# A change to a kernel

A Trainium2 kernel in raw Bass. Each change is traced through the code before it is run; then its result is given, and at the end why.

## The inputs

From the reference program:

~~~python
D_MODEL = 1024
BATCH = 1
SEQ = 1024
DEPTH = 1
CTX_LEN = 256
GRID_W = 64
CHUNK = 128
RET_HEADS = 4
RET_QK_DIM = 128
RET_V_DIM = 128
RET_WIDTH = RET_HEADS * RET_V_DIM
GMLP_GROUPS = 4
GMLP_GROUP_DIM = 128
GMLP_WIDTH = GMLP_GROUPS * GMLP_GROUP_DIM
MIX_WIDTH = RET_WIDTH + GMLP_WIDTH
IN_COLS = 4 * RET_WIDTH + 2 * GMLP_WIDTH
D_FF = 2816
N_MOD = 9
ROPE_BASE = 10000.0
EPS = 1e-6
kernel_name = "hybrid_retention_gmlp_macaron_dit"
_drawn_inputs = setup_inputs
def setup_inputs(seed: int = 0) -> dict:
    key = jax.random.key(seed)
    ks = jax.random.split(key, 20)
    f32 = jnp.float32
    nrm = lambda k, s, sc: jax.random.normal(k, s, f32) * sc
    base_rate = np.log(-np.log(1.0 - 2.0 ** (-5.0 - np.arange(RET_HEADS)))).astype(np.float32)
    ret_decay = jnp.asarray(base_rate)[None, None, :] + nrm(ks[12], (DEPTH, 2, RET_HEADS), 0.05)
    return {
        "x": nrm(ks[0], (BATCH, SEQ, D_MODEL), 1.0),
        "c": nrm(ks[1], (BATCH, D_MODEL), 1.0),
        "ctx": nrm(ks[2], (BATCH, CTX_LEN, D_MODEL), 1.0),
        "c_ctx": nrm(ks[3], (D_MODEL,), 1.0),
        "w_ada": nrm(ks[4], (DEPTH, D_MODEL, N_MOD * D_MODEL), 0.02),
        "b_ada": nrm(ks[5], (DEPTH, N_MOD * D_MODEL), 0.02),
        "norm_g": 1.0 + nrm(ks[6], (DEPTH, 3, D_MODEL), 0.02),
        "ffn1_w1": nrm(ks[7], (DEPTH, D_MODEL, 2 * D_FF), D_MODEL ** -0.5),
        "ffn1_w2": nrm(ks[8], (DEPTH, D_FF, D_MODEL), D_FF ** -0.5),
        "w_in": nrm(ks[9], (DEPTH, D_MODEL, IN_COLS), D_MODEL ** -0.5),
        "ret_decay": ret_decay,
        "gmlp_ws": nrm(ks[10], (DEPTH, GMLP_GROUPS, CHUNK, CHUNK), 0.5 * CHUNK ** -0.5),
        "gmlp_bs": 1.0 + nrm(ks[11], (DEPTH, GMLP_GROUPS, CHUNK), 0.02),
        "w_out": nrm(ks[13], (DEPTH, MIX_WIDTH, D_MODEL), MIX_WIDTH ** -0.5),
        "ffn2_w1": nrm(ks[14], (DEPTH, D_MODEL, 2 * D_FF), D_MODEL ** -0.5),
        "ffn2_w2": nrm(ks[15], (DEPTH, D_FF, D_MODEL), D_FF ** -0.5),
        "final_g": 1.0 + nrm(ks[16], (D_MODEL,), 0.02),
    }
def setup_inputs(seed=0):
    import zlib
    import numpy as np
    out = dict(_drawn_inputs(seed))
    spreads = {}
    factors = {}
    for name, (base, spread) in spreads.items():
        noise = np.random.default_rng([zlib.crc32(name.encode()), seed]).standard_normal(out[name].shape)
        drawn = base * np.exp(spread * noise) if base else spread * noise
        out[name] = __import__('jax').numpy.asarray(drawn.astype(out[name].dtype))
    for name, factor in factors.items():
        out[name] = (out[name] * factor).astype(out[name].dtype)
    return out
~~~

## The kernel

This version passes the check below. Parts that the changes do not touch are left out, as marked.

~~~python
from collections import namedtuple
from contextlib import ExitStack
import numpy as np
import concourse.bass as bass
from concourse import mybir
ALU = mybir.AluOpType
ACT = mybir.ActivationFunctionType
F32 = mybir.dt.float32
F32R = mybir.dt.float32r
P = 128
D = 1024
KT = D // P
SEQ, CTX = 1024, 256
# ... lines 14 to 19 left out
TB = 512
# ... lines 21 to 38 left out
BLOCKS = [(1, 0, CTX), (0, 0, TB), (0, TB, TB)]
# ... lines 40 to 42 left out
ADA_DVE = (3,)
ADA_PE = tuple(n for n in range(8) if n not in ADA_DVE)
ADA_SPLIT = (6, 7)
ADA_CTX = 20
ADA_PAIR = 14
ADA_SUMS = (5, 6, 5, 5) + (6, 5, 5, 5) * 3
ADA_FIRST_ADDS = {1: 1, 4: 2, 7: 3, 9: 4, 12: 5}
NRING = 6
ADA_PERIODS = {14 + i: ADA_CTX + i for i in range(8)}
ADA_STEPS = tuple(range(ADA_CTX + 8, N_ADA))
NM = 7
A0, B_, A1, D_ = 0, 1, 7, 6
HALF = NF // 2
STEPS = NM * HALF
NSLOT = 6
CTX_OPERANDS = 2 * NF
MAJOR = 4
SUMS = 4 * HALF
ORDER = (0, 1, 2, 3, 4, 6, 5)
Y_BANKS, Z_BANKS = (2, 3, 4, 5), (0, 1, 6, 7)
COLUMN_STEPS = ((26, 8, ADA_STEPS[:2]), (70, 24, ADA_STEPS[2:5]))
EVICT = ((0, 1), (0, 1), (0, 0), (1, 0), (1, 0), (0, 0), (1, 1))
DIRECT = (2, 3, 4, 5)
SLOT1 = (0, 1, 4, 2, 3, 5, 6)
ORDER1 = (0, 1, 6, 2, 3, 4, 5)
def mixer_fills():
    fills, late = [], []
    for i, (kind, a, p) in enumerate(MIX_UNITS):
        if kind == "ctx":
            fills.append((i, a, p, 0))
        elif kind == "out":
            fills += [(i, "out", a, 2 * p + t) for t in range(2)]
        elif a in ("v", "vg"):
            fills += [(i, a, p, j) for j in range(4)]
            if a == "v":
                if p == 0:
                    fills += [(i, "state0", d, 0) for d in range(2)]
                h = 2 * p
                head = lambda h, *names: [(i, name, h, j) for name in names for j in range(2)]
                fills += head(h, "kt", "score", "uf", "ub", "o") + head(h + 1, "kt", "score")
                fills += [(i, "ysum", h, 0)] + head(h + 1, "uf", "ub") + head(h, "yscale") + head(h + 1, "o")
                late = [[(i + 1, "ysum", h + 1, 0)], [(i + 1, "yscale", h + 1, j) for j in range(2)]]
        else:
            for n in range(4):
                t, tb = (n % 2, n // 2) if (a, p) in (("k", 0), ("u", 1)) else (n // 2, n % 2)
                fills.append((i, a, 2 * p + t, tb))
                if a == "u":
                    fills.append((i, "mixed", 2 * p + t, tb))
                if late:
                    fills += late.pop(0)
    return fills
FILLS = mixer_fills()
FILL = {(name, a, b): n for n, (_, name, a, b) in enumerate(FILLS)}
LAST_FILL = [max(n for n, f in enumerate(FILLS) if f[0] == i and f[1] in (a, kind)) for i, (kind, a, _) in enumerate(MIX_UNITS)]
FIRST_FILL = [min(n for n, f in enumerate(FILLS) if f[0] == i) for i in range(len(MIX_UNITS))]
SCALED = {p: [(1, 2 * (p - 11) + k) for k in range(2)] for p in range(11, 15)}
SCALED.update({p: [(2, 4 * (p - 16) + k) for k in range(4)] for p in (16, 17)})
TOKENS = {15: [(1, k) for k in range(4)], 16: [(1, k) for k in range(4, 8)], 17: [(2, k) for k in range(4)],
          18: [(2, k) for k in range(4, 8)]}
Block = namedtuple("Block", ("wraw wsum wh wl m p1 u2 u3 c11 c12 c22 g2 g1 fp fyd"))
def ada_sums_done(p):
    return sum(ADA_SUMS[:max(0, p + 1)])
def ada_units_done(p):
    return 8 + 2 * (ada_sums_done(p) // ADA_PAIR)
def sums_place(j):
    return ((j + 1) // 2 % 2, (j + 1) % 2) if j else (0, 0)
def sums_count(a):
    return min(a, ADA_CTX - 1) - 8 + len(ADA_DVE) + 1 + 2 * max(0, a - ADA_CTX + 1)
def latent_load_count(a):
    return 16 * (3 + (a - ADA_CTX) // 2 + 1)
def layer(nc, x, ctx, c2, ada_units, w_units, w2_units, b_ada, norm_g, final_g, decay, ws, bs, cosine, sine, consts, powers, ident, out):
    stack = ExitStack()
    spill = nc.dram_tensor("ctx_stream", (P, KT, CTX), F32, kind="Internal").ap()
    def scratch(name, n, width):
        return [nc.dram_tensor(f"{name}{f}", (n, P, width), F32, kind="Internal").ap() for f in range(2)]
    gated_dram = scratch("gated", NF, SEQ)
    first_sum_dram = scratch("first_gated_sum", HALF, TB)
    gated_sum_dram = scratch("gated_sums", HALF, 3 * TB)
    weight_sum_dram = scratch("down_weight_sums", HALF, 4 * TB)
    with stack:
# ... lines 123 to 129 stand in the diff
            top[0] += n
            return at(name, shape, dt, top[0] - n)
        HIGHS = top[0]
        HH = keep("HH", [P, KT, SEQ], F32R)
        LOWS = top[0]
        HL = keep("HL", [P, KT, SEQ], F32R)
        W = top[0]
        WR = keep("WR", [P, 2, KT, UC], F32)
        WH = keep("WH", [P, 2, KT, UC], F32R)
        WL = keep("WL", [P, 2, KT, UC], F32R)
        MODS = keep("MODS", [P, NMOD * KT, 2], F32)
        BA = keep("BA", [P, NMOD * KT, 2], F32)
        GAIN = keep("GAIN", [P, 3, KT, 2], F32)
        GATE = keep("GATE", [P, 3, KT, 2], F32)
# ... lines 144 to 150 stand in the diff
        RS = keep("RS", [P, 32], F32)
        NEGH = keep("NEGH", [P, 32], F32)
        LG = keep("LG", [P, 8], F32)
        IDX = keep("IDX", [P, Z_END], F32)
        Z = keep("Z", [P, 8, Z_END], F32)
        X = keep("X", [P, KT, SEQ], F32)
        XC = at("XC", [P, KT, CTX], F32, R - 64)
        HCH = at("HCH", [P, KT, CTX], F32R, R + 8192 - 64)
        HCL = at("HCL", [P, KT, CTX], F32R, R + 16384 - 64)
        AWP = [at(f"AWP{j}", [P, 2, KT, UC], F32, (HIGHS, LOWS)[j // 2] + 16384 * (j % 2)) for j in range(4)]
        AW = [AWP[j // 2][:, j % 2] for j in range(8)]
        AS = at("AS", [P, 2, 2, 2, UC], F32, R + 24576)
        ROWS = at("ROWS", [4, 2, UC], F32, R + 42496)
        AWL = {n: at(f"AWL{n}", [P, KT, UC], F32R, LOWS + 8192 * (n % 4)) for n in ADA_SPLIT}
# ... lines 165 to 180 stand in the diff
        MIXER, LATER = at("ACC1", [P, TB], F32, R + 65536), at("ACC2", [P, TB], F32, R + 28672)
        SQ_X, SQ_MIX, SQ_LATER = squares("SQX", 4, TB, 40960), squares("SQ1", 4, TB, 57344), squares("SQ2", 2, TB, 24576)
        NB = {(0, 0): (squares("SQ0", 2, TB, 8192), FIRST), (0, 1): (SQ_X, FIRST), (0, 2): (SQ_X, FIRST),
              (1, 0): (squares("SQ10", KT, CTX, 57344), MIXER), (1, 1): (SQ_MIX, MIXER), (1, 2): (SQ_MIX, MIXER)}
        for place in (2, 3):
            for b in (1, 2):
                NB[place, b] = (SQ_LATER, LATER)
        HF = {0: [at(f"HF0_{n}", [P, CTX], F32, R + 16384 + 1024 * n) for n in range(KT)],
              1: [at(f"HF1_{n}", [P, TB], F32, R + 69632 + 2048 * n) for n in range(4)]}
        KF = at("KF", [P, 2, SEQ], F32, R)
        QF = at("QF", [P, 2, SEQ], F32, R + 8192)
        V = at("V", [P, NCH, UC], F32, R + 16384)
        KZ = [at(f"KZ{d}", [P, NCH, P], F32, R + 24576 + 4096 * d) for d in range(2)]
        PM = at("PM", [P, NCH, P], F32, R + 32768)
        XI = at("XI", [P, 8, P], F32, R + 36864)
        RET = at("RET", [P, HEADS, SEQ], F32, R + 40960)
        KC = at("KC", [P, 2, 2, HEADS, P], F32, R + 40960)
        VC = at("VC", [P, 2, HEADS * P], F32, R + 49152)
        CST = at("CST", [P, C_END], F32, R + 53248)
        DT = at("DT", [P, 2, P], F32, R + 55872)
        COS = at("COS", [P, SEQ], F32, R + 57344)
        SIN = at("SIN", [P, SEQ], F32, R + 61440)
        V2 = at("V2", [P, NCH, UC], F32, R + 57344)
        DM = at("DM", [P, HEADS, P], F32, R + 65536)
        TMP = at("TMP", [P, 2, TB], F32, R + 69632)
        S0 = at("S0", [P, 2, HEADS, P], F32, R + 73728)
        GM = at("GM", [P, GROUPS, SEQ], F32, R)
        MIXD = at("MIXD", [P, 2, TB], F32, R + 24576)
        GU = at("GU", [P, 2, TB], F32, R + 28672)
        WST = at("WST", [P, GROUPS, P], F32, R + 32768)
        BB = at("BB", [P, GROUPS, P], F32, R + 34816)
        BST = at("BST", [P, 16, 6], F32, R + 67584)
        MV = at("MV", [P, 16, 2], F32, R + 67584 + 384)
        ST = at("ST", [P, 3, 4, P], F32, W + 8192)
        SG1 = at("SG1", [P, TB], F32, W + 14336)
        HB = [at(f"HB{q}", [P, SEQ], F32, W + o) for q, o in enumerate((16384, 24576))]
        U2 = at("U2", [P, TB], F32, W + 20480)
        U5 = at("U5", [P, TB], F32, W + 22528)
        WB = at("WB", [P, 5, TB], F32, W + 28672)
        TBF = at("TBF", [P, 3, TB], F32, W + 38912)
        AWB = at("AWB", [P, KT, UC], F32, W + 28672)
        ASB = at("ASB", [P, 2, UC], F32, W + 36864)
        WVH = at("WVH", [P, NM, 4, P], F32R, R + 49152)
        WVL = at("WVL", [P, NM, 4, P], F32R, R + 63488)
        B11, B12 = at("B11", [P, 4, TB], F32, R), at("B12", [P, 4, TB], F32, R + 8192)
        B21, B22 = at("B21", [P, 4, TB], F32, R + 16384), at("B22", [P, 4, TB], F32, R + 40960)
        V2H, V2L = at("V2H", [P, 4, TB], F32R, R + 24576), at("V2L", [P, 4, TB], F32R, R + 40960)
        V3H, V3L = at("V3H", [P, 4, TB], F32R, R), at("V3L", [P, 4, TB], F32R, R + 8192)
        V4H, V4L = at("V4H", [P, 4, TB], F32R, R + 32768), at("V4L", [P, 4, TB], F32R, R + 16384)
        RAW1 = at("RAW1", [P, KT, UC], F32, R + 32768)
        HHF, HLF = at("HHF", [P, KT, SEQ], F32, HIGHS), at("HLF", [P, KT, SEQ], F32, LOWS)
        SLOTS = []
        for j, o in enumerate((24576, 40960, 49152)):
            SLOTS.append((at(f"DRAW{j}", [P, 2, TB], F32, R + o)[:, :, :], at(f"DLOW{j}", [P, 2, TB], F32R, R + o)[:, :, :],
                          at(f"DHIGH{j}", [P, 2, TB], F32R, R + o + 4096)[:, :, :]))
        for k in (0, 2, 4):
            SLOTS.append((HLF[:, k:k + 2, TB:SEQ], HL[:, k:k + 2, TB:SEQ], HH[:, k:k + 2, TB:SEQ]))
        SQT = [HHF, HLF]
        OUT = [at(f"OUT{b}", [P, KT, TB], F32, o) for b, o in enumerate((R, R + 40960))]
        PS = [stack.enter_context(nc.psum_tensor(f"PS{b}", [P, 512], F32)) for b in range(8)]
        ST_BANK, RB_BANK = PS[6], PS[7]
        sem = lambda name: stack.enter_context(nc.semaphore(name))
        s_c = sem("c_loaded")
        s_const = sem("const_loaded")
        s_cst = sem("decay_consts_loaded")
        s_rope = sem("rope_loaded")
        s_gw = sem("gmlp_weights_loaded")
        s_x = [sem(f"x_loaded{b}") for b in range(3)]
        s_first = [sem(f"ada_loaded{j}") for j in range(8)]
        s_adv = sem("ada_sums_ready")
        s_raw = [sem(f"unit_loaded{s}") for s in range(2)]
        s_hi = sem("unit_high_done")
        s_half = sem("first_unit_low_half_done")
        s_lo = [sem(f"unit_low_done{s}") for s in range(2)]
        s_w2raw = [sem(f"ctx_down_unit_loaded{s}") for s in range(2)]
        s_cs = sem("silu_c_ready")
        s_ada = sem("ada_product_ready")
        s_awh = sem("ada_high_done")
        s_awl = sem("ada_low_done")
        s_rows = sem("ada_rows_copied")
        s_asum = sem("ada_sum_chain")
        s_as0 = sem("ada_first_product_done")
        s_col = sem("ada_columns_ready")
        s_mods = sem("mods_done")
        s_coef = sem("coefficients_ready")
# ... lines 266 to 271 left out
        s_rb = sem("norm_scale_ready")
        s_xm = sem("scaled_done")
# ... lines 274 to 349 left out
        J = {key: j for j, key in enumerate(NORMS)}
# ... lines 351 to 421 left out
        def streams(b):
            return (XCB, HCHB, HCLB) if b == 0 else (X, HH, HL)
        block = stack.enter_context(nc.Block())
        @block.sync
        def _(sp):
# ... lines 427 to 479 left out
            def feed_forward(f, at_step):
# ... lines 481 to 520 left out
                def load_step(s):
# ... lines 522 to 532 left out
                    for a, src in enumerate(step_sources(f, s)):
# ... lines 534 to 615 left out
        def _(pool):
# ... lines 617 to 640 left out
            def feed_forward(f):
# ... lines 642 to 679 left out
                if f:
                    for n, slot in enumerate(DIRECT):
# ... lines 682 to 741 left out
            for n, (i, name, a, b) in enumerate(FILLS):
# ... lines 743 to 779 left out
        def _(act):
# ... lines 781 to 832 left out
            def ctx_product_high(p):
                act.wait_ge(s_prod, p + 1)
                act.activation(PRH[:, p % 2, :], PR[:, p % 2, :], ACT.Copy).then_inc(s_rh, 1)
            high(0, 16)
            first_adds(0)
            for p in range(NF):
# ... lines 839 to 841 left out
                act.activation(PR[:, p % 2, :], PS[p % 2][:, 0:CTX], ACT.Silu).then_inc(s_silu, 1)
# ... lines 843 to 1063 left out
            for n, (i, name, a, b) in enumerate(FILLS):
# ... lines 1065 to 1110 left out
                if (name, a, b) == ("out", 1, 4):
                    act.wait_ge(BS[1].wraw, 16)
                    for n, slot in enumerate(DIRECT):
# ... lines 1114 to 1135 left out
        def _(dve):
# ... lines 1137 to 1141 left out
            link(dve.memset(ONES[:, :], 1.0))
# ... lines 1143 to 1321 left out
            def ctx_down_low(p):
# ... lines 1323 to 1326 left out
                dve.tensor_tensor(PRL[:, p % 2, :], PR[:, p % 2, :], PRH[:, p % 2, :].bitcast(F32),
                                  ALU.subtract).then_inc(s_rl, 1)
            for p in range(NF):
# ... lines 1330 to 1373 left out
                dve.tensor_tensor(PR[:, p % 2, :], PR[:, p % 2, :], PS[p % 2][:, CTX:2 * CTX], ALU.mult).then_inc(s_prod, 1)
            ctx_down_low(NF - 1)
            def feed_forward(f, at_step):
# ... lines 1377 to 1501 left out
                else:
                    dve.wait_ge(s_yb, NF)
                    dve.wait_ge(s_x[0], 32)
                    for k in range(KT):
                        xv, c = XCB[:, k, :], k % 2 * CTX
                        dve.scalar_tensor_tensor(xv, PS[2 + k // 2][:, c:c + CTX], GATE[:, 0, k, 1:2], xv,
# ... lines 1508 to 1545 left out
            def mixer_opening(s):
# ... lines 1547 to 1559 left out
                if s == 34:
                    dve.wait_ge(s_rb, J[1, 0] + 1)
                    for k in range(KT):
                        dve.tensor_tensor(XC[:, k, :], XC[:, k, :], scale_bank(1, 0)[:, 0:CTX], ALU.mult).then_inc(s_xm, 1)
# ... lines 1564 to 1643 left out
            for n, (i, name, a, b) in enumerate(FILLS):
# ... lines 1645 to 1762 left out
        def _(pe):
# ... lines 1764 to 1767 left out
            def norm_sum(place, b):
# ... lines 1769 to 1772 left out
                for c in range(n // P):
                    ins = pe.matmul(ST_BANK[:, c:c + 1], acc[:, c * P:(c + 1) * P], ONES[:, 0:1], start=True, stop=True)
                ins.then_inc(s_st, 1)
            def norm_scale(place, b):
# ... lines 1777 to 1779 left out
                earlier = [i for i, key in enumerate(NORMS[:j]) if scale_bank(*key) is bank]
# ... lines 1781 to 1793 left out
            def ctx_columns(n, j):
                pe.wait_ge(s_adv, j + 1)
                r, u = sums_place(j)
                for c in range(4):
                    t, v = c // 2, c % 2
                    ins = pe.matmul(PS[6][:, 16 + 4 * (n % 4) + c:17 + 4 * (n % 4) + c],
                                    AS[:, r, v, u, t * P:(t + 1) * P], ONES[:, 0:1], start=True, stop=True)
                ins.then_inc(s_col, 1)
            def latent_columns(a):
                _, acc, bank = latent_places(a)
                pe.wait_ge(s_adv, sums_count(a))
                for t in range(2):
                    c = 16 + 2 * (a % 8) + t
                    ins = pe.matmul(bank[:, c:c + 1], acc[:, t * P:(t + 1) * P], ONES[:, 0:1], start=True, stop=True)
# ... lines 1808 to 1850 left out
            def ctx_gate_up(p):
# ... lines 1852 to 1858 left out
                for half in range(2):
                    cols = slice(half * P, (half + 1) * P)
                    for k in range(KT):
# ... lines 1862 to 1865 left out
                        ins = mm3(bank[:, half * CTX:(half + 1) * CTX], WH[:, slot, k, cols], WL[:, slot, k, cols],
                                  HCHB[:, k, :], HCLB[:, k, :], k == 0, k == KT - 1)
                ins.then_inc(s_gu, 1)
            def ctx_down(p):
                pe.wait_ge(s_rl, 2 * p + 2)
                for d in range(KT):
                    dst = PS[2 + d // 2][:, d % 2 * CTX:(d % 2 + 1) * CTX]
                    wh, wl = (t[p % 2][:, d * P:(d + 1) * P] for t in (W2H, W2L))
                    pe.matmul(dst, wh, PRH[:, p % 2, :], start=p == 0 and d % 2 == 0, stop=False, skip_group_check=True)
                    pe.matmul(dst, wh, PRL[:, p % 2, :], start=False, stop=False, skip_group_check=True)
                    ins = pe.matmul(dst, wl, PRH[:, p % 2, :], start=False, stop=p == NF - 1, skip_group_check=True)
# ... lines 1877 to 1893 left out
            def square_sum(t, k, ready, first=False):
                pe.wait_ge(*ready)
                for c in range(4):
                    ins = pe.matmul(ST_BANK[:, c:c + 1], SQT[t][:, k, c * P:(c + 1) * P], ONES[:, 0:1],
# ... lines 1898 to 2060 left out
            for n, (i, name, a, b) in enumerate(FILLS):
# ... lines 2062 to 2147 left out
                elif name == "ysum":
                    for j in range(2):
                        pe.wait_ge(*release(FILL["o", a, j]))
                    for c in range(NCH):
                        ins = pe.matmul(ps[:, c:c + 1], KF[:, hh, c * P:(c + 1) * P], ONES[:, 0:1], start=True, stop=True)
# ... lines 2153 to 2193 left out
def _tables():
# ... lines 2195 to 2210 left out
    for n, v in enumerate((CHUNK - 1 - p, p, CTX - 1 - p, CTX - 1 - P - p, p, P + p, CHUNK + 0 * p)):
        powers[:, n] = v
    return (np.concatenate([cosine, cosine]), np.concatenate([sine, -sine]), c, powers, np.eye(P, dtype=np.float32))
def kernel(x, c, ctx, c_ctx, w_ada, b_ada, norm_g, ffn1_w1, ffn1_w2, w_in, ret_decay,
# ... lines 2215 to 2224 left out
    for i, (kind, part, p) in enumerate(MIX_UNITS):
# ... lines 2226 to 2252 left out
~~~

## The check

Each version is built for the chip and then run in the instruction-level simulator with its race detector on. The run must end, and the outputs must be finite and agree with the reference within bounds. A version can fail by a data race, a semaphore race, a deadlock, NaN or inf, wrong values, a read of memory that it has not written, or a refusal by the build. The simulator fills memory that was never written with NaN and refuses most reads of bytes that still belong to an earlier tile. The race detector takes semaphore waits and drains, with what follows from them, as order. Queue order serves between TensorE's matmuls and transposes, except in the row-tile case below; on another engine it does not order a compute instruction's write after an earlier compute instruction's read, whatever the distance. It also counts as data races, when nothing orders them, two engines on one PSUM bank and 32-partition quadrant, reads included; two matmuls from different row tiles of one tiling mode into one bank and quadrant; and two Pool instructions in which different Q7 cores both read or both write the same 16 partitions, the cores being counted from each operand's start partition. A wait on an engine's compute instruction covers its earlier compute instructions. Most reads of SBUF or PSUM bytes last written under another tensor's name are refused, padding included.

## Change 1, to the kernel above

~~~diff
--- before.py
+++ after.py
@@ -123,7 +123,7 @@
         def at(name, shape, dt, offset):
             return nc.alloc_sbuf_tensor_at(name, shape, dt, offset=offset)
         R = 256
-        top = [R + 78080]
+        top = [R + 78336]
         def keep(name, shape, dt):
             n = 4 * int(np.prod(shape[1:]))
             n += -n % 32
@@ -144,7 +144,7 @@
         NG = keep("NG", [P, 3, KT], F32)
         FG = keep("FG", [P, KT], F32)
         ID = keep("ID", [P, P], F32)
-        ONES = keep("ONES", [P, P], F32)
+        ONES = keep("ONES", [P, 32], F32)
         CIN = keep("CIN", [P, KT, 2], F32)
         CS = keep("CS", [P, KT, 2], F32)
         MS = keep("MS", [P, 32], F32)
@@ -165,16 +165,16 @@
         CSS = at("CSS", [P, KT, 4], F32R, R + 41472)
         SEL = at("SEL", [4, 2], F32, R + 41728)
         XCB = at("XCB", [P, KT, CTX], F32, R + 32768)
-        HCHB = at("HCHB", [P, KT, CTX], F32R, R + 49152 + 64)
-        HCLB = at("HCLB", [P, KT, CTX], F32R, R + 57344 + 64)
+        HCHB = at("HCHB", [P, KT, CTX], F32R, R + 49152 + 192)
+        HCLB = at("HCLB", [P, KT, CTX], F32R, R + 57344 + 192)
         W2R, W2L, W2H = [], [], []
-        for j, o in enumerate((32768, 65664)):
+        for j, o in enumerate((32768, 65792)):
             W2R.append(at(f"W2R{j}", [P, D], F32, R + o))
             W2L.append(at(f"W2L{j}", [P, D], F32R, R + o))
             W2H.append(at(f"W2H{j}", [P, D], F32R, R + o + 4096))
-        PR = at("PR", [P, 2, CTX], F32, R + 73920)
-        PRL = at("PRL", [P, 2, CTX], F32R, R + 73920)
-        PRH = at("PRH", [P, 2, CTX], F32R, R + 75968)
+        PR = at("PR", [P, 2, CTX], F32, R + 74176)
+        PRL = at("PRL", [P, 2, CTX], F32R, R + 74176)
+        PRH = at("PRH", [P, 2, CTX], F32R, R + 76224)
         def squares(name, ring, n, offset):
             return at(name, [P, ring, n], F32, R + offset)
         FIRST = at("ACC0", [P, TB], F32, R + 12288)
~~~

### Trace

1. The diff by hunk.
- `top = [R + 78080]` becomes 78336: HH, HL, WR, WH, WL and every later kept tensor up to ID move up 256 B.
- `ONES` shrinks from `[P, P]` to `[P, 32]`: CIN, CS, MS, RS, NEGH, LG, IDX, Z and X move by 256 - 384 = -128 B.
- HCHB and HCLB move from +64 to +192 (128 B up).
- Slot 1 of W2R, W2L and W2H moves from 65664 to 65792 (128 B up); slot 0 stays at 32768.
- PR and PRL move from 73920 to 74176, PRH from 75968 to 76224 (256 B up). No semaphore, PSUM bank or loop changes.

2. Space and alignment. Old ONES took 4·128 = 512 B, the new one takes 128 B; both are multiples of 32, so `n += -n % 32` adds nothing. With the base 256 B higher, the end of X is 128 B lower than before, so no growth. The new offsets 78336, 49344, 57536, 65792, 74176 and 76224 are all multiples of 64. The Trainium skill's SBUF page asks only that a 4-byte operand start at a multiple of 4, which holds.

3. Does the low region still end below HH? PRH is `[P, 2, CTX]` of 4 bytes, 2·256·4 = 2048 B, so it ends at R+78272. HH starts at R+78336. The gap is 64 B, as it was (78016 against 78080). WVL spans 63488 + 7·4·128·4 = 77824, S0 ends at 73728 + 4096 = 77824, HF1_3 ends at 75776 + 2048 = 77824. Nothing else printed reaches 78272, so HH is untouched from below.

4. The tensors of the context feed-forward that live together, in bytes from R:
- HCHB 49344 to 57536.
- HCLB 57536 to 65728; it begins exactly where HCHB ends, as at 57408 before.
- W2R1/W2L1 65792 to 69888, W2H1 69888 to 73984.
- PR/PRL 74176 to 76224.
- PRH 76224 to 78272.
There is no overlap. W2L still aliases W2R at the same offset, and PRL still aliases PR, so the in-place split `dve.tensor_tensor(PRL[:, p % 2, :], PR[:, p % 2, :], PRH...)` keeps its exact aliasing. For p = 0 it covers 74176 to 75200, for p = 1 75200 to 76224, for p = NF-1 one of those two rows again.

5. Do names anchored on the moved base stay consistent? AWP, AWL, HHF and HLF take HIGHS or LOWS, both read from `top[0]` after the new base. ST, SG1, HB, U2, U5, WB, TBF, AWB and ASB take W. Each alias moves 256 B with its partner, and the late SLOTS use HLF, HL and HH. No alias is anchored by a literal above the low region, so none is left behind.

6. Does any consumer need more than 32 columns of ONES? The printed uses:
- `dve.memset(ONES[:, :], 1.0)` writes whatever the shape is.
- norm_sum: `acc[:, c * P:(c + 1) * P], ONES[:, 0:1]`, c = 0 to 3 for a 512 block.
- ctx_columns and latent_columns: `ONES[:, 0:1]` as the moving operand.
- square_sum and ysum: `ONES[:, 0:1]` too.
In every one ONES is the moving operand with N = 1 and all 128 partitions as contraction; the 128-wide operand is acc, AS, SQT or KF. Column 0 exists and is written by the memset. The body of norm_scale is left out, so whether it reads ONES is not visible; the broadcast there could use ID, and no printed line reads a second column.

7. Who writes column 0 before the first read? The memset is linked on DVE as before, and it still writes all bytes of the new tensor. The order that protected column 0 is unchanged, since no wait moved. Reading unwritten bytes is thus excluded at the printed uses.

8. Could the moved HCHB and HCLB collide with a later tensor that was not already tied to them? Chunk k of HCHB was 49216 + 1024k and is now 49344 + 1024k.
- k = 0: 49344 to 50368, inside VC, WVH, DRAW2 ranges, as before.
- k = 6: 55488 to 56512 meets CST (ending at 55808) and DT (55872 to 56896); the old 55360 to 56384 met both too.
- k = 7: 56512 to 57536 meets DT and, by 192 B, the tensors starting at 57344 (SQ10, SQ1, COS, V2). Before, the overlap was 64 B with the same tensors.
HCLB k = 0 is 57536 to 58560, meeting SQ10 squares 0 and 1; the old 57408 to 58432 met the same two. HCLB k = 7 is 64704 to 65728, meeting the last square and 192 B of ACC1 and DM; the old one met 64 B of each. The set of overlapping tensors is equal, and whatever wait ordered each pair likely still orders it.

9. The same question for the slot 1 weights and products. W2R1 at 65792 to 69888 meets ACC1 and DM (to 67584), BST, MV, and TMP and HF1_0 from 69632; the old 65664 to 69760 met them also. W2H1 at 69888 to 73984 meets HF1_0, HF1_1 and HF1_2 (from 73728) and S0; the old end 73856 was past 73728 too. PR row 0, 74176 to 75200, lies in HF1_2; row 1, 75200 to 76224, crosses into HF1_3 at 75776, as the old 74944 to 75968 did. PRH rows start in HF1_3, before and after. No new pair appears.

10. Does anything stale remain in a newly covered sliver? The bytes 78080 to 78272 are new to PRH; `act.activation(PRH[:, p % 2, :], ...)` writes each row whole before DVE and PE read it under `s_rh` and `s_rl`. Row 1 spans 77248 to 78272 and is fully written on p = 1. HH begins later, so no foreign name writes there.

11. Forecast. No printed line breaks: the space shrinks, the coexisting buffers stay disjoint, and the overlapping pairs across phases are the old ones. The riskiest new access is a read of ONES beyond column 31; every printed reader uses `ONES[:, 0:1]`, which closes it as far as the lines show. The left-out norm_scale body keeps a small doubt. A pass is expected.

Verdict before the run: it passes the check (chance of passing: 90 in 100).

### Result

The version passed the check. It also gave the right result on a Trainium2 chip.

## Why change 1 passed

A near version failed with a data race:

~~~text
RaceCondition: Single-core race (core 0)
WRITE(B22_156) without proper synchronization with prior op READ(HCHB_85) which is PE instruction #1361, but this WRITE is only synchronized with PE instructions through #1358.
Prior Instruction I-10700 :  PE Matmult out=[dt.float32@PS1_set:[[512, 128], [1, 256]]] in=[dt.float32r@HCHB_85_set:[[2048, 128], [1, 256]], dt.float32r@WL_53_set:[[4096, 128], [1, 128]]] start_tensor_calc=False stop_tensor_calc=False tile_size=(128, 128) tile_position=(0, 0) 
[cut]
~~~

From that version to this one:

~~~diff
--- before.py
+++ after.py
@@ -124,5 +124,5 @@
             return nc.alloc_sbuf_tensor_at(name, shape, dt, offset=offset)
         R = 256
-        top = [R + 78080]
+        top = [R + 78336]
         def keep(name, shape, dt):
             n = 4 * int(np.prod(shape[1:]))
@@ -145,5 +145,5 @@
         FG = keep("FG", [P, KT], F32)
         ID = keep("ID", [P, P], F32)
-        ONES = keep("ONES", [P, P], F32)
+        ONES = keep("ONES", [P, 32], F32)
         CIN = keep("CIN", [P, KT, 2], F32)
         CS = keep("CS", [P, KT, 2], F32)
@@ -166,19 +166,19 @@
         SEL = at("SEL", [4, 2], F32, R + 41728)
         XCB = at("XCB", [P, KT, CTX], F32, R + 32768)
-        HCHB = at("HCHB", [P, KT, CTX], F32R, R + 49152 - 64)
-        HCLB = at("HCLB", [P, KT, CTX], F32R, R + 57344 - 64)
+        HCHB = at("HCHB", [P, KT, CTX], F32R, R + 49152 + 192)
+        HCLB = at("HCLB", [P, KT, CTX], F32R, R + 57344 + 192)
         W2R, W2L, W2H = [], [], []
-        for j, o in enumerate((32768, 65536)):
+        for j, o in enumerate((32768, 65792)):
             W2R.append(at(f"W2R{j}", [P, D], F32, R + o))
             W2L.append(at(f"W2L{j}", [P, D], F32R, R + o))
             W2H.append(at(f"W2H{j}", [P, D], F32R, R + o + 4096))
-        PR = at("PR", [P, 2, CTX], F32, R + 73920)
-        PRL = at("PRL", [P, 2, CTX], F32R, R + 73920)
-        PRH = at("PRH", [P, 2, CTX], F32R, R + 75968)
+        PR = at("PR", [P, 2, CTX], F32, R + 74176)
+        PRL = at("PRL", [P, 2, CTX], F32R, R + 74176)
+        PRH = at("PRH", [P, 2, CTX], F32R, R + 76224)
         def squares(name, ring, n, offset):
             return at(name, [P, ring, n], F32, R + offset)
-        FIRST = at("ACC0", [P, TB], F32, R + 45056)
+        FIRST = at("ACC0", [P, TB], F32, R + 12288)
         MIXER, LATER = at("ACC1", [P, TB], F32, R + 65536), at("ACC2", [P, TB], F32, R + 28672)
-        SQ_X, SQ_MIX, SQ_LATER = squares("SQX", 4, TB, 8192), squares("SQ1", 4, TB, 57344), squares("SQ2", 2, TB, 24576)
+        SQ_X, SQ_MIX, SQ_LATER = squares("SQX", 4, TB, 40960), squares("SQ1", 4, TB, 57344), squares("SQ2", 2, TB, 24576)
         NB = {(0, 0): (squares("SQ0", 2, TB, 8192), FIRST), (0, 1): (SQ_X, FIRST), (0, 2): (SQ_X, FIRST),
               (1, 0): (squares("SQ10", KT, CTX, 57344), MIXER), (1, 1): (SQ_MIX, MIXER), (1, 2): (SQ_MIX, MIXER)}
~~~

The easiest place to break is the lower edge of HCHB. `B22` is declared at `R + 40960` as `[P, 4, TB]`, 8192 B, so it ends at 49152. The passing line `HCHB = at("HCHB", [P, KT, CTX], F32R, R + 49152 + 192)` starts at 49344, 192 B past that end. The kernel before the change started at 49216, 64 B past it.

The near version had `R + 49152 - 64`, a start of 49088. Its chunk 0 (49088 to 50112) therefore shared 64 B, 49088 to 49152, with the tail of B22's last row. The message names that pair: the write of B22 against a PE matmul reading HCHB, PE instruction #1361, while the write was synchronized only through #1358. Chunk 0 is the only chunk that reaches B22, so the read is likely k = 0. The rule is that two accesses to the same bytes, at least one of them a write, need an order; here the bytes are disjoint, so none is needed.

The upper side also holds: HCLB ends at 65728 below W2R1 at 65792, W2H1 ends at 73984 below PR at 74176, and PRH ends at 78272 below HH at 78336. `SQX` at 40960 also ends at 49152, clear of HCHB.

The trace in hindsight. The forecast was right. Step 8 decided it: moving HCHB and HCLB up by 128 B leaves the same overlapping tensors, and the printed ranges recount to that. It listed tensors that overlap and the growth at 57344 and 65536, but did not test the lower edge, B22's end at 49152, where the near version raced.

Step 10 is too narrow in "The bytes 78080 to 78272 are new to PRH": the old PRH, at 75968, ended at 78016, so the new bytes are 78016 to 78272.

Step 6 rested on the left-out norm_scale body; the pass settles for the simulator that no read goes wrong with 32 columns of ONES. Step 8's claim that existing waits order the old pairs also rested on left-out lines, and the clean race-detector run settles it there.

To carry over. When a hand-placed SBUF tensor is shifted by a few bytes, compute both of its edges against every tensor that ends or starts there, since an overlap as small as 64 B with a neighbour is a data race where one access of a pair is a write and nothing orders the pair.
